# A change to a kernel

A Trainium2 kernel in Tile. Each change is traced through the code before it is run; then its result is given, and at the end why.

## The inputs

From the reference program:

~~~python
D_MODEL = 2048
BATCH = 1
SEQ = 256
DEPTH = 1
MIX_WIDTH = D_MODEL // 2
N_BRANCHES = 3
EPS = 1e-6
CHUNK = 128
GM_WIDTH = MIX_WIDTH
GM_GROUP_CH = 128
GM_GROUPS = GM_WIDTH // GM_GROUP_CH
S5_WIDTH = MIX_WIDTH
S5_GROUP_CH = 16
S5_GROUPS = S5_WIDTH // S5_GROUP_CH
S5_STATE = 64
DT_MIN = 1e-3
DT_MAX = 1e-1
SB_WIDTH = MIX_WIDTH
SB_HEAD_DIM = 128
SB_HEADS = SB_WIDTH // SB_HEAD_DIM
SB_BLOCK = 128
PROJ_COLS = 2 * GM_WIDTH + S5_WIDTH + 3 * SB_WIDTH + N_BRANCHES * D_MODEL
D_FF = 4 * D_MODEL
CHUNK_2 = 64
D_A = 768
K_A = 31
POOL_WINDOWS = (2, 4, 8, 16)
N_POOL_GROUPS = 4
POOL_GROUP = 128
D_B = N_POOL_GROUPS * POOL_GROUP
D_C = 768
K_C = 3
D_IN = 2 * D_A + D_B + 3 * D_C
N_BRANCH = 3
D_FF_2 = 4 * D_MODEL
_first_inputs = second_inputs
_narrow_inputs = second_inputs
_drawn_inputs = setup_inputs
def setup_inputs(seed=0):
    out = dict(first_inputs(seed))
    for name, value in second_inputs(seed + 1).items():
        if name != "x":
            out[name + "_2"] = value
    return out
def setup_inputs(seed=0):
    import zlib
    import numpy as np
    out = dict(_drawn_inputs(seed))
    spreads = {}
    factors = {'gm_norm_g': 3.339,
     's5_lambda_re': 64.0,
     's5_lambda_im': 30.184,
     's5_log_dt': 30.168,
     's5_b_re': 42.136,
     's5_b_im': 42.216,
     's5_c_re': 41.984,
     's5_c_im': 41.72,
     's5_b_glu': 29.852}
    for name, (base, spread) in spreads.items():
        noise = np.random.default_rng([zlib.crc32(name.encode()), seed]).standard_normal(out[name].shape)
        drawn = base * np.exp(spread * noise) if base else spread * noise
        out[name] = __import__('jax').numpy.asarray(drawn.astype(out[name].dtype))
    for name, factor in factors.items():
        out[name] = (out[name] * factor).astype(out[name].dtype)
    return out
~~~

## The kernel

This version passes the check below. Parts that the changes do not touch are left out, as marked.

~~~python
import math
from contextlib import ExitStack
import numpy as np
import concourse.bass as bass
import concourse.tile as tile
from concourse import mybir
from concourse._compat import with_exitstack
F32 = mybir.dt.float32
F32R = mybir.dt.float32r
I32 = mybir.dt.int32
AF = mybir.ActivationFunctionType
ALU = mybir.AluOpType
PSUM = bass.MemoryType.PSUM
P = 128
T = 256
D = 2048
EPS = 1e-6
WIDE = ("gg", "ao", "bo", "co", "s5", "q", "k", "v", "wo", "mi", "mo", "o2", "up", "dn")
DEBUG = True
KT = D // P
SLOTS = 8
UW = SLOTS * P
UNIT_NS = SLOTS * 325
VEC = [
    ("g1", 16), ("b_gate", 48), ("gm_g", 8), ("lre", 32), ("lim", 32), ("ldt", 32),
    ("s5_d", 8), ("b_glu", 8), ("g2", 16), ("gf", 16), ("gmix", 16), ("b_gate2", 48),
    ("b_glu2", 12), ("wdwa", 186), ("bdwa", 6), ("lng", 6), ("lnb", 6), ("pscale", 4),
    ("wdwc", 18), ("gmlp", 16), ("gfin", 16),
]
VOFF = {}
_o = 0
for _n, _w in VEC:
    VOFF[_n] = _o
    _o += _w
VECW = _o
CST = [("ident", 128), ("tri", 128), ("ones", 128), ("mask", 384), ("causal", 128), ("poolr", 64)]
COFF = {}
_o = 0
for _n, _w in CST:
    COFF[_n] = _o
    _o += _w
CSTW = _o
POOL_W = (2, 4, 8, 16)
def plan():
    units = []
    def full(arr, col, key, kt=KT, k0=0):
        s = [(arr, k0 + k, col, key) for k in range(kt)]
        for i in range(0, kt, SLOTS):
            units.append(s[i:i + SLOTS])
    for m in range(8):
        full("w_in", 16 + m, ("s5", m))
    for m in range(8):
        full("w_in", 8 + m, ("gv", m))
    for h in range(8):
        full("w_in", 24 + h, ("q", h))
        full("w_in", 32 + h, ("k", h))
        full("w_in", 40 + h, ("v", h))
    for m in range(8):
        full("w_in", m, ("gu", m))
    def gate(n, m):
        full("w_in", 48 + 16 * n + m, ("ga%d" % n, m))
    for m in range(2):
        gate(0, m)
        gate(2, m)
    for m in range(16):
        if m >= 1 and m + 1 < 16:
            gate(0, m + 1)
            gate(2, m + 1)
        full("br0", m, ("br0", m), 8)
        full("br2", m, ("br2", m), 8)
    for m in range(3):
        gate(1, m)
    for m in range(8):
        full("w_glu", m, ("glu", m), 8)
    for m in range(16):
        if m >= 3:
            gate(1, m)
        full("br1", m, ("br1", m), 8)
    for m in range(16):
        full("w_out", m, ("wo", m))
    for f in range(2):
        for m in range(32):
            full("w_mlp_in", 32 * f + m, ("mi%d" % f, m))
        for m in range(16):
            full("w_mlp_out", m, ("mo%d" % f, m), 32, 32 * f)
    for j in range(6):
        full("w_in_2", 6 + j, ("zg", j))
        full("w_in_2", j, ("zv", j))
    for j in range(6):
        full("w_in_2", 22 + j, ("gc", j))
        full("w_in_2", 28 + j, ("xv", j))
        full("w_in_2", 16 + j, ("gb", j))
    for j in range(4):
        full("w_in_2", 12 + j, ("zb", j))
    flat = []
    def more(arr, col, key, kt):
        flat.extend((arr, k, col, key) for k in range(kt))
    def gates2(m):
        more("w_gate_2", 16 + m, ("gg1", m), KT)
        more("w_gate_2", 32 + m, ("gg2", m), KT)
    gates2(0)
    for m in range(16):
        if m + 1 < 16:
            gates2(m + 1)
        more("b_out", m, ("bo", m), 4)
        more("c_out", m, ("co", m), 6)
    more("w_gate_2", 0, ("gg0", 0), KT)
    for m in range(16):
        if m + 1 < 16:
            more("w_gate_2", m + 1, ("gg0", m + 1), KT)
        more("a_out", m, ("ao", m), 6)
    units += [flat[i:i + SLOTS] for i in range(0, len(flat), SLOTS)]
    for m in range(16):
        full("w_o_2", m, ("o2", m))
    for f in range(2):
        for m in range(32):
            full("w_up_2", 32 * f + m, ("up%d" % f, m))
        for m in range(16):
            full("w_down_2", m, ("dn%d" % f, m), 32, 32 * f)
    return units
def wide(key):
    return key[0][:2] in WIDE
class Body:
    def __init__(self, ctx, tc, wts, xT, vec, cst, bcmp, bpad, cpad, gmw, gmb, wgrp, out):
        self.ctx, self.tc, self.nc = ctx, tc, tc.nc
        self.wts, self.xT, self.vecd, self.cstd = wts, xT, vec, cst
        self.bcmp, self.bpad, self.cpad, self.gmw, self.gmb, self.wgrpd, self.out = bcmp, bpad, cpad, gmw, gmb, wgrp, out
        self.units = plan()
        self.vcost, self.acost, self.vlast = 0.0, 0.0, None
        self.late = []
        self.bgs = []
        self.n = 0
        self.pending = []
        self.names = 0
    def nm(self, s):
        self.names += 1
        return "%s_%d" % (s, self.names)
    def vadd(self, out, rate, fixed, *ins):
        n = 1
        for d in out.shape[1:]:
            n *= d
        self.vcost += n * rate + fixed
        if any(not isinstance(a, float) and a.tensor.name == self.vlast for a in ins):
            self.vcost += 125
        self.vlast = out.tensor.name
    def tt(self, out, a, b, op):
        self.nc.vector.tensor_tensor(out=out, in0=a, in1=b, op=op)
        self.vadd(out, 1.04, 70, a, b)
    def mul(self, out, a, b):
        self.tt(out, a, b, ALU.mult)
    def add(self, out, a, b):
        self.tt(out, a, b, ALU.add)
    def sub(self, out, a, b):
        self.tt(out, a, b, ALU.subtract)
    def ts(self, out, a, s1, op0, s2=None, op1=None):
        if op1 is None:
            self.nc.vector.tensor_scalar(out, a, s1, None, op0=op0)
        else:
            self.nc.vector.tensor_scalar(out, a, s1, s2, op0=op0, op1=op1)
        self.vadd(out, 0.52, 130, a)
    def stt(self, out, a, s, b, op0, op1):
        self.nc.vector.scalar_tensor_tensor(out=out, in0=a, scalar=s, in1=b, op0=op0, op1=op1)
        self.vadd(out, 1.04, 130, a, b)
    def aadd(self, out, fixed):
        n = 1
        for d in out.shape[1:]:
            n *= d
        self.acost += n * 0.83 + fixed
    def act(self, out, in_, func, **kw):
        self.nc.scalar.activation(out=out, in_=in_, func=func, **kw)
        self.aadd(out, 200 + 95 * sum(not isinstance(v, float) for v in kw.values()))
    def cp(self, out, in_):
        self.nc.scalar.copy(out, in_)
        self.aadd(out, 100)
    def mm(self, out, lhsT, rhs, start=True, stop=True):
        self.nc.tensor.matmul(out, lhsT, rhs, start=start, stop=stop)
    def tp(self, out, in_):
        self.nc.tensor.transpose(out, in_, self.C("ident"))
    def V(self, name, i=0, w=1):
        o = VOFF[name] + i
        return self.vec[:, o:o + w]
    def C(self, name):
        o = COFF[name]
        return self.cst[:, o:o + dict(CST)[name]]
    def b1(self, nm="b1"):
        if nm in ("zg", "pl", "va", "lo") and self.phlb is not None:
            return self.pc.tile([P, T], F32, tag="b1b", name=self.nm(nm), bufs=10)
        return self.pb1.tile([P, T], F32, tag="b1", name=self.nm(nm), bufs=self.nb1)
    def take(self, what, n=1):
        while self.free[what] < n:
            yield 1
        self.free[what] -= n
    def give(self, what, n=1):
        self.free[what] += n
    def bps(self):
        yield from self.take("bg")
        return self.pps.tile([P, 512], F32, tag="bg", name=self.nm("bg"), bufs=4)
    def hl(self, which="hl"):
        pool, n = (self.phl, self.nhl) if which == "hl" else (self.phlb, 16)
        return pool.tile([P, 2 * T], F32R, tag=which, name=self.nm(which), bufs=n)
    def hl_parts(self, v, which="hl", scale=None):
        t = self.hl(which)
        hi, lo = t[:, 0:T], t[:, T:2 * T]
        if scale is None:
            self.cp(hi, v)
            return t, lambda: self.sub(lo, v, hi.bitcast(F32))
        self.act(hi, v, AF.Copy, scale=scale)
        return t, lambda: self.stt(lo, v, scale, hi.bitcast(F32), ALU.mult, ALU.subtract)
    def to_hl(self, v, which="hl", scale=None):
        t, low = self.hl_parts(v, which, scale)
        self.late.append(low)
        return t
    def hl_gen(self, v, which="hl", scale=None):
        t, low = self.hl_parts(v, which, scale)
        yield 1
        low()
        return t
    def spawn(self, gen, last=False):
        self.bgs.append([gen, 0, last])
        self.bgs.sort(key=lambda e: e[2])
    def run_bg(self, credit, acredit=1e9, force=False, only=None):
        v0, a0 = self.vcost, self.acost
        for e in list(self.bgs):
            if only is not None and e[2] != only:
                continue
            while force or (e[1] <= self.n and self.vcost - v0 < credit and self.acost - a0 < acredit):
                try:
                    r = next(e[0])
                except StopIteration:
                    self.bgs.remove(e)
                    break
                if r:
                    e[1] = self.n + r
                    break
        return self.vcost - v0, self.acost - a0
    def need(self, d, k):
        i = 0
        while k not in d:
            if i == 0 and DEBUG:
                print("forced", k, "at unit", self.n)
            i += 1
            assert i < 2000, k
            self.run_bg(0, force=True, only=False if i < 300 else None)
        return d[k]
    def tokens(self, *src):
        ps = yield from self.bps()
        for i, x in enumerate(src):
            for h in range(2):
                self.mm(ps[:, 2 * i + h:2 * i + h + 1], x[:, 128 * h:128 * h + 128], self.C("ones")[:, 0:1])
        return ps[:, 0:2 * len(src)]
    def warm(self, func):
        t = self.ptk.tile([P, 4], F32, tag="warm", name=self.nm("wm"), bufs=1)
        self.nc.vector.memset(t, 1.0)
        self.act(t, t, func)
    def tok(self, n=2):
        return self.ptk.tile([P, 4], F32, tag="tk", name=self.nm("tk"), bufs=12)[:, 0:n]
    def rsqrt(self, v):
        t, y = self.tok(), self.tok()
        self.act(t, v, AF.Sqrt)
        yield 0
        self.nc.vector.reciprocal(y, t)
        self.vcost += 100
        for _ in range(2):
            self.mul(t, y, y)
            self.stt(t, t, -0.5, v, ALU.mult, ALU.mult)
            self.stt(y, t, 1.5, y, ALU.add, ALU.mult)
        return y
    def spread(self, y):
        ps = yield from self.bps()
        for h in range(2):
            self.mm(ps[:, 128 * h:128 * h + 128], y[:, h:h + 1].to_broadcast([P, P]), self.C("ident"))
        return ps[:, 0:T]
    def spread_sb(self, y, nm):
        ps = yield from self.spread(y)
        yield 1
        r = self.b1(nm)
        self.cp(r, ps)
        self.give("bg")
        return r
    def rstd(self, src, n, nm="r"):
        ps = yield from self.tokens(src)
        yield 1
        v = self.tok()
        self.ts(v, ps, 1.0 / n, ALU.mult, EPS, ALU.add)
        self.give("bg")
        y = yield from self.rsqrt(v)
        yield 1
        r = yield from self.spread_sb(y, nm)
        return r
    def ss_feed(self, key, v, first, scale=None):
        kw = {} if scale is None else {"scale": scale}
        if first:
            self.SS[key] = self.b1("ss")
            self.act(self.SS[key], v, AF.Square, **kw)
        else:
            t = self.b1("sq")
            self.act(t, v, AF.Square, **kw)
            self.late.append(lambda: self.add(self.SS[key], self.SS[key], t))
    def norm_gen(self, key, n=D):
        if key != "x":
            yield 1
        self.R[key] = yield from self.rstd(self.SS[key], n)
    def load(self, n):
        if n >= len(self.units):
            return
        t = self.pw.tile([P, UW], F32, tag="raw", name=self.nm("raw"), bufs=4)
        self.nc.sync.dma_start(out=t, in_=self.wts[n])
        self.raws[n] = t
    def split_hi(self, n):
        if n >= len(self.units):
            return
        raw = self.raws[n]
        hi = self.pw.tile([P, UW], F32R, tag="hi", name=self.nm("hi"), bufs=3)
        lo = self.pw.tile([P, UW], F32R, tag="lo", name=self.nm("lo"), bufs=3)
        self.nc.scalar.copy(hi, raw)
        self.w[n] = (hi, lo)
    def split_lo(self, n):
        if n >= len(self.units):
            return
        hi, lo = self.w[n]
        self.nc.vector.tensor_tensor(out=lo, in0=self.raws.pop(n), in1=hi.bitcast(F32), op=ALU.subtract)
        self.vlast = None
    def split(self, n):
        self.split_hi(n)
        self.split_lo(n)
    def matmuls(self, n):
        hi, lo = self.w.pop(n)
        for s, (_, k, _, key) in enumerate(self.units[n]):
            if key not in self.ps:
                self.ps[key] = [self.pps.tile([P, 2 * T], F32, tag="mm", name=self.nm("mm"), bufs=4), 0]
            ps, done = self.ps[key]
            total = self.total[key]
            x = self.rhs(key, k)
            wh, wl = hi[:, s * P:(s + 1) * P], lo[:, s * P:(s + 1) * P]
            last = done == total - 1
            if wide(key):
                self.mm(ps, wh, x, start=(done == 0), stop=False)
                self.mm(ps[:, T:2 * T], wl, x[:, 0:T], start=False, stop=last)
            else:
                self.mm(ps[:, 0:T], wh, x[:, 0:T], start=(done == 0), stop=False)
                self.mm(ps[:, 0:T], wh, x[:, T:2 * T], start=False, stop=False)
                self.mm(ps[:, 0:T], wl, x[:, 0:T], start=False, stop=last)
            self.ps[key][1] = done + 1
            if done == total - 1:
                self.pending.append((key, ps))
                del self.ps[key]
    def rhs(self, key, k):
        g = key[0]
        if g in ("s5", "q", "k", "v", "gv", "gu", "ga0", "ga1", "ga2"):
            return self.h1[k]
        if g == "br0":
            return self.need(self.ya, k)
        if g == "br2":
            return self.need(self.yc, k)
        if g == "br1":
            return self.yb[k]
        if g == "glu":
            return self.need(self.g5h, k)
        if g in ("wo", "o2"):
            return self.mg[k]
        if g[:2] in ("mi", "up"):
            return self.h2[k]
        if g[:2] in ("mo", "dn"):
            return self.ff[k % 32]
        if g in ("zg", "zv", "gc", "xv", "gb", "zb", "gg0", "gg1", "gg2"):
            return self.h3[k]
        return self.need({"ao": self.za, "bo": self.zb, "co": self.zc}[g], k)
    def take_low(self, key, ps):
        if not wide(key) or key[0][:2] in ("mo", "dn", "wo", "o2"):
            return None
        t = self.b1("lo")
        self.cp(t, ps[:, T:2 * T])
        return t
    def evac(self, key, ps, low):
        g, m = key
        if low is not None:
            self.add(low, low, ps[:, 0:T])
            ps = low
        elif not wide(key):
            ps = ps[:, 0:T]
        getattr(self, "ev_" + g.rstrip("0123456789") if g not in ("s5", "o2") else "ev_" + g)(g, m, ps)
    def scale_ready(self, key):
        g = key[0]
        if g in ("s5", "q", "k", "v", "gv", "gu", "ga0", "ga1", "ga2"):
            return "x" in self.R
        if g[:2] in ("mi", "up"):
            return {"mi": "h2", "up": "h4"}[g[:2]] in self.R
        if g[0] == "z" or g[:2] in ("gc", "xv", "gb", "gg"):
            return "h3" in self.R
        return True
    def scaled(self, ps, r, nm):
        t = self.b1(nm)
        self.mul(t, ps, self.need(self.R, r))
        return t
    def add_both(self, x, ps):
        self.add(x, x, ps[:, 0:T])
        self.add(x, x, ps[:, T:2 * T])
    def ev_s5(self, g, m, ps):
        r = self.need(self.R, "x")
        self.mul(self.u5[:, m].rearrange("p (i c) -> p c i", c=64), ps.rearrange("p (c i) -> p c i", i=4),
                 r.rearrange("p (c i) -> p c i", i=4))
        self.s5_ready = m + 1
    def ev_q(self, g, m, ps):
        self.qkv[g, m] = self.scaled(ps, "x", "q")
    ev_k = ev_q
    def ev_v(self, g, m, ps):
        self.ev_q(g, m, ps)
        self.spawn(self.attention(m))
    def ev_gv(self, g, m, ps):
        t = self.gv[m] = self.scaled(ps, "x", "gv")
        self.act(t, t, AF.Gelu_apprx_tanh)
        self.ss_feed("gm", t, m == 0)
        if m == 7:
            self.spawn(self.gmlp())
    def ev_gu(self, g, m, ps):
        t = self.scaled(ps, "x", "gu")
        self.act(t, t, AF.Gelu_apprx_tanh)
        self.gu[m] = t
    def ev_ga(self, g, m, ps):
        t = self.scaled(ps, "x", "sg")
        self.act(t, t, AF.Sigmoid, bias=self.V("b_gate", 16 * int(g[2]) + m))
        self.sg[g[2], m] = t
    def ev_br(self, g, m, ps):
        t = self.sg.pop((g[2], m))
        self.mul(t, t, ps)
        if g == "br0":
            self.pm[m] = t
        elif g == "br2":
            self.add(self.pm[m], self.pm[m], t)
            if m == 15:
                self.br_done = True
        else:
            if m == 0:
                self.phase2()
            p = self.pm.pop(m)
            self.add(t, t, p)
            self.mg[m] = self.to_hl(t, "hlb")
    def ev_glu(self, g, m, ps):
        t = self.b1("glu")
        self.act(t, ps, AF.Sigmoid, bias=self.V("b_glu", m))
        y = self.b1("yb")
        self.mul(y.rearrange("p (c i) -> p i c", i=4), t.rearrange("p (i c) -> p i c", c=64),
                 self.u5[:, m].rearrange("p (i c) -> p i c", c=64))
        self.yb[m] = self.to_hl(y)
    def prefetch_x(self, m):
        if m % 4:
            return
        t = self.pc.tile([P, 4, T], F32, tag="x1", name=self.nm("x1"), bufs=4)
        self.nc.gpsimd.dma_start(out=t, in_=self.xT[:, m:m + 4, :])
        for j in range(4):
            self.x1[m + j] = t[:, j]
        self.x1g[m // 4] = t
    def ev_wo(self, g, m, ps):
        x = self.x1[m]
        self.add_both(x, ps)
        self.h2[m] = self.to_hl(x, "hl", self.V("g2", m))
        self.ss_feed("h2", x, m == 0)
        if m == 15:
            self.spawn(self.norm_gen("h2"))
    def ff_feed(self, r, m, ps):
        t = self.b1("ff")
        self.stt(t, ps, 0.0, self.need(self.R, r), ALU.max, ALU.mult)
        self.act(t, t, AF.Square)
        self.ff[m] = self.to_hl(t, "hl" if m < 16 else "hlb")
    def ev_mi(self, g, m, ps):
        self.ff_feed("h2", m, ps)
    def ev_mo(self, g, m, ps):
        x = self.x1[m]
        self.add_both(x, ps)
        if g == "mo1":
            self.h3[m] = self.to_hl(x, "hl", self.gfm[:, m:m + 1])
            self.ss_feed("n1", x, m == 0)
            self.ss_feed("n2", x, m == 0, self.V("gf", m))
            if m == 15:
                self.spawn(self.norm_mid())
    def norm_mid(self):
        yield 1
        ps = yield from self.tokens(self.SS["n1"], self.SS["n2"])
        yield 1
        va, vb = self.tok(), self.tok()
        self.ts(va, ps[:, 0:2], 1.0 / D, ALU.mult, EPS, ALU.add)
        self.ts(vb, va, EPS, ALU.mult)
        self.stt(vb, ps[:, 2:4], 1.0 / D, vb, ALU.mult, ALU.add)
        self.give("bg")
        rb = yield from self.rsqrt(vb)
        yield 1
        self.R["h3"] = yield from self.spread_sb(rb, "rb")
        ra = yield from self.rsqrt(va)
        yield 1
        ra = yield from self.spread_sb(ra, "ra")
        for m in range(16):
            x = self.x1[m]
            self.stt(x, x, self.V("gf", m), ra, ALU.mult, ALU.mult)
            yield 0
        self.y_ready[0] = True
    def ev_zg(self, g, m, ps):
        t = self.scaled(ps, "h3", "zg")
        self.act(t, t, AF.Sigmoid, bias=self.V("b_glu2", 6 + m))
        self.sg["z", m] = t
    def ev_zv(self, g, m, ps):
        t = self.scaled(ps, "h3", "zv")
        u = self.pad("ua", 30)
        self.stt(u[:, 30:30 + T], t, self.V("b_glu2", m), self.sg.pop(("z", m)), ALU.add, ALU.mult)
        self.spawn(self.conv_a(m, u), True)
    def pad(self, nm, w):
        t = self.pc.tile([P, 30 + T], F32, tag="pad", name=self.nm(nm), bufs=8)
        self.nc.gpsimd.memset(t[:, 0:w], 0.0)
        return t
    def conv_a(self, j, u):
        a = self.b1("va")
        self.ts(a, u[:, 0:T], self.V("wdwa", 31 * j), ALU.mult, self.V("bdwa", j), ALU.add)
        yield 0
        for k in range(1, 31):
            self.stt(a, u[:, k:k + T], self.V("wdwa", 31 * j + k), a, ALU.mult, ALU.add)
            yield 0
        self.va[j] = a
        if len(self.va) == 6:
            self.spawn(self.lnorm())
    def lnorm(self):
        s = self.b1("s")
        self.add(s, self.va[0], self.va[1])
        for j in range(2, 6):
            self.add(s, s, self.va[j])
            yield 0
        yield 2
        ps = yield from self.tokens(s)
        yield 1
        mu = self.tok()
        self.ts(mu, ps, 1.0 / 768, ALU.mult)
        self.give("bg")
        yield 1
        mu = yield from self.spread_sb(mu, "mu")
        yield 1
        for j in range(6):
            self.sub(self.va[j], self.va[j], mu)
            yield 0
        for j in range(6):
            t = self.b1("sq")
            self.act(t, self.va[j], AF.Square)
            yield 1
            if j:
                self.add(s, s, t)
            else:
                s = t
        yield 2
        r = yield from self.rstd(s, 768)
        yield 1
        for j in range(6):
            self.mul(self.va[j], self.va[j], r)
            yield 0
            if j % 2:
                self.spawn(self.silu(j - 1))
                self.spawn(self.silu(j))
    def silu(self, j):
        yield 1
        v, t, y = self.va[j], self.b1("t"), self.b1("y")
        self.act(t, v, AF.Sigmoid, scale=self.V("lng", j), bias=self.V("lnb", j))
        self.ts(y, v, self.V("lng", j), ALU.mult, self.V("lnb", j), ALU.add)
        yield 1
        self.mul(y, y, t)
        yield 1
        self.za[j] = yield from self.hl_gen(y)
    def ev_gc(self, g, m, ps):
        self.sg[g, m] = self.scaled(ps, "h3", "gc")
    def ev_xv(self, g, m, ps):
        t = self.scaled(ps, "h3", "xv")
        u = self.pad("uc", 2)
        self.mul(u[:, 2:2 + T], t, self.sg.pop(("gc", m)))
        self.sg["uc", m] = u
    def ev_gb(self, g, m, ps):
        t = self.scaled(ps, "h3", "gb")
        self.spawn(self.conv_c(m, self.sg.pop(("uc", m)), t))
    def conv_c(self, j, u, gb):
        a = self.b1("vc")
        self.ts(a, u[:, 0:T], self.V("wdwc", 3 * j), ALU.mult)
        for k in (1, 2):
            self.stt(a, u[:, k:k + T], self.V("wdwc", 3 * j + k), a, ALU.mult, ALU.add)
        yield 0
        self.mul(a, a, gb)
        self.zc[j] = yield from self.hl_gen(a)
    def ev_zb(self, g, m, ps):
        u = self.pad("ub", 16)
        self.mul(u[:, 16:16 + T], ps, self.need(self.R, "h3"))
        self.spawn(self.pool_b(m, u))
    def pool_b(self, j, u):
        w = POOL_W[j]
        cur, step = u, 1
        while step < w:
            nxt = self.pc.tile([P, 30 + T], F32, tag="pad", name=self.nm("pl"), bufs=8)
            lo = 2 * step - 1
            self.add(nxt[:, lo:16 + T], cur[:, lo:16 + T], cur[:, lo - step:16 + T - step])
            cur, step = nxt, 2 * step
            yield 0
        s = cur[:, 16:16 + T]
        self.mul(s[:, 0:16], s[:, 0:16], self.C("poolr")[:, 16 * j:16 * j + 16])
        t = self.b1("pl")
        self.stt(t, s, 1.0 / w, u[:, 16:16 + T], ALU.mult, ALU.subtract)
        yield 2
        ps = (yield from self.bps())[:, 0:T]
        self.mm(ps, self.wgrp[:, j, :], t)
        yield 1
        self.zb[j] = yield from self.hl_gen(ps, "hl", self.V("pscale", j))
        self.give("bg")
    def ev_gg(self, g, m, ps):
        t = self.scaled(ps, "h3", "gg")
        self.act(t, t, AF.Sigmoid, bias=self.V("b_gate2", 16 * int(g[2]) + m))
        self.sg[g[2], m] = t
    def ev_bo(self, g, m, ps):
        t = self.sg.pop(("1", m))
        self.mul(t, t, ps)
        self.pm[m] = t
    def ev_co(self, g, m, ps):
        t = self.sg.pop(("2", m))
        self.mul(t, t, ps)
        self.add(self.pm[m], self.pm[m], t)
    def ev_ao(self, g, m, ps):
        t = self.sg.pop(("0", m))
        self.mul(t, t, ps)
        self.add(t, t, self.pm.pop(m))
        self.mg[m] = self.to_hl(t, "hlb")
    def ev_o2(self, g, m, ps):
        self.need(self.y_ready, 0)
        x = self.x1[m]
        self.add_both(x, ps)
        self.h2[m] = self.to_hl(x, "hl", self.V("gmlp", m))
        self.ss_feed("h4", x, m == 0)
        if m == 15:
            self.spawn(self.norm_gen("h4"))
    def ev_up(self, g, m, ps):
        self.ff_feed("h4", m, ps)
    def ev_dn(self, g, m, ps):
        x = self.x1[m]
        self.add_both(x, ps)
        if g == "dn1":
            self.ss_feed("fin", x, m == 0)
            if m == 0:
                self.warm(AF.Sqrt)
            self.act(x, x, AF.Copy, scale=self.V("gfin", m))
            if m == 15:
                self.spawn(self.final())
    def final(self):
        ps = yield from self.tokens(self.SS["fin"])
        v = self.tok()
        self.ts(v, ps, 1.0 / D, ALU.mult, EPS, ALU.add)
        y = yield from self.rsqrt(v)
        ps = yield from self.spread(y)
        r = self.b1("r")
        self.cp(r, ps)
        sent = 0
        for m in range(16):
            x = self.x1[m]
            if m % 3 == 2:
                self.nc.gpsimd.tensor_tensor(out=x, in0=x, in1=r, op=ALU.mult)
            else:
                self.mul(x, x, ps)
            if m in (0, 1, 3, 7, 11, 15):
                q = self.nc.scalar if m in (1, 7, 15) else self.nc.sync
                q.dma_start(out=self.out[:, sent:m + 1, :], in_=self.x1g[m // 4][:, sent % 4:m % 4 + 1, :])
                sent = m + 1
    def attention(self, h):
        q, k, v = (self.qkv.pop((g, h)) for g in "qkv")
        yield from self.take("at", 3)
        zp = yield from self.bps()
# ... lines 664 to 669 left out
        def at(nm):
            return self.pa.tile([P, 384], F32, tag="at", name=self.nm(nm), bufs=6)
# ... lines 672 to 706 left out
    def gmlp(self):
        while not self.us_done:
            yield 1
        wb = self.pa.tile([P, 2, 8, 128], F32, tag="gu", name="gmw", bufs=1)
# ... lines 711 to 723 left out
    def gm_pair(self, i, w, b):
# ... lines 725 to 731 left out
        vs = self.pa.tile([P, 512], F32, tag="wt", name=self.nm("gms"), bufs=2)
# ... lines 733 to 740 left out
        ts = []
# ... lines 742 to 770 left out
    def s5_tables(self):
        st = self.pa.tile([P, 10, 32], F32, tag="st", name="st", bufs=1)
        sti = self.pa.tile([P, 32], I32, tag="sti", name="sti", bufs=1)
        self.AR = self.pa.tile([P, 11, 32], F32, tag="AR", name="AR", bufs=1)
        self.AI = self.pa.tile([P, 11, 2, 32], F32, tag="AI", name="AI", bufs=1)
        self.K = self.pa.tile([P, 2, 32], F32, tag="K", name="K", bufs=1)
# ... lines 777 to 806 left out
        AR, AI = self.AR, self.AI
# ... lines 808 to 813 left out
        are, aim = AR[:, 0, :], AI[:, 0, 1, :]
# ... lines 815 to 844 left out
    def s5(self):
        yield from self.s5_tables()
        AR, AI, u5 = self.AR, self.AI, self.u5
        kb = [self.pa.tile([P, 3, P], F32, tag="kb", name=self.nm("kb"), bufs=2) for _ in range(2)]
        for t in kb:
            self.nc.gpsimd.memset(t, 0.0)
        def T(i):
            return self.pa.tile([P, 512], F32, tag="T%d" % i, name=self.nm("T"), bufs=1)
        E, US = None, None
# ... lines 854 to 866 left out
        for half in range(2):
            ts = slice(16 * half, 16 * half + 16)
            AB = self.pa.tile([P, 2, 16, 4, 16], F32, tag="AB", name=self.nm("AB"), bufs=1)
            Bc = self.pa.tile([P, 2, 16, 16], F32, tag="Cq", name=self.nm("Bc"), bufs=1)
# ... lines 871 to 882 left out
            if half == 0:
# ... lines 884 to 886 left out
                US = self.pa.tile([P, 16, 2, 64], F32, tag="gu", name="US", bufs=1)
# ... lines 888 to 895 left out
                E = self.pa.tile([P, 2, 32, 65], F32, tag="S", name="E", bufs=1)
# ... lines 897 to 899 left out
            for j in range(5):
# ... lines 901 to 910 left out
                if j < 4:
                    yield from self.take("wt")
                    W = self.pa.tile([P, 512], F32, tag="wt", name=self.nm("wt"), bufs=2)
# ... lines 914 to 925 left out
        V = E[:, :, :, 1:65].rearrange("p r t (b j) -> p r t b j", j=8)
# ... lines 927 to 947 left out
        for qd in range(4):
            sl = slice(8 * qd, 8 * qd + 8)
            C = self.pa.tile([P, 2, 8, 32], F32, tag="Cq", name=self.nm("Cq"), bufs=1)
            B = self.pa.tile([P, 2, 8, 32], F32, tag="Bq", name=self.nm("Bq"), bufs=1)
            self.nc.gpsimd.dma_start(out=C, in_=self.cpad[:, qd])
            self.nc.gpsimd.dma_start(out=B, in_=self.bpad[:, qd])
            CA = self.pa.tile([P, 4, 2, 8, 32], F32, tag="AB", name=self.nm("CA"), bufs=1)
# ... lines 955 to 990 left out
            for bl in range(2):
# ... lines 992 to 1000 left out
                for ri in range(2):
                    for i in range(3):
                        for q in range(4):
                            self.mm(ps[pp[q], 64 * i:64 * i + 64], CA[:, i + 1, ri, 4 * bl + q, :],
                                    E[:, ri, 4 * m + q, 0:64], False, ri == 1 and i == 2)
                yield 1
                self.stt(u5[:, m], u5[:, m], self.V("s5_d", m), ps, ALU.mult, ALU.add)
# ... lines 1008 to 1013 left out
        lows = []
        for m in range(8):
            t, low = self.hl_parts(u5[:, m])
            lows.append((m, t, low))
        yield 1
        for m, t, low in lows:
            low()
            self.g5h[m] = t
            yield 0
    def phase2(self):
        while self.bgs:
            self.run_bg(0, force=True)
        self.ctx_a.close()
        self.phlb = self.ctx.enter_context(self.tc.tile_pool(name="hlb", bufs=1))
        self.pc = self.ctx.enter_context(self.tc.tile_pool(name="pc", bufs=1))
        self.wgrp = self.pc.tile([P, 4, 128], F32, tag="wgrp", name="wgrp", bufs=1)
        self.nc.gpsimd.dma_start(out=self.wgrp, in_=self.wgrpd)
        self.gfm = self.pc.tile([P, 16], F32, tag="gfm", name="gfm", bufs=1)
        self.mul(self.gfm, self.V("gf", 0, 16), self.V("gmix", 0, 16))
    def start(self):
        nc = self.nc
        xs = self.pa.tile([P, 16, T], F32, tag="S", name="xs", bufs=1)
        nc.scalar.dma_start(out=self.vec[:, 0:16], in_=self.vecd[:, 0:16])
        self.warm(AF.Sqrt)
        for i in range(4):
            nc.sync.dma_start(out=xs[:, 4 * i:4 * i + 4, :], in_=self.xT[:, 4 * i:4 * i + 4, :])
            if i in (0, 2):
                self.load(i // 2)
        for i in range(2, 4):
            self.load(i)
        nc.sync.dma_start(out=self.vec[:, 16:], in_=self.vecd[:, 16:])
        nc.sync.dma_start(out=self.cst, in_=self.cstd)
        self.h1 = {}
        ss = [self.pa.tile([P, 4, T], F32, tag=g, name=self.nm("sq"), bufs=1) for g in ("gu", "AB")]
        ss += [self.u5[:, 0:4], self.u5[:, 4:8]]
        def feed(i):
            for k in range(4 * i, 4 * i + 4):
                self.h1[k], low = self.hl_parts(xs[:, k, :], "hl", self.V("g1", k))
                low()
        def square(i):
            self.act(ss[i], xs[:, 4 * i:4 * i + 4, :], AF.Square)
        feed(0)
        self.split(0)
        feed(1)
        feed(2)
        self.split(1)
        feed(3)
        def gen():
            for i in range(4):
                square(i)
            yield 1
            self.add(ss[0], ss[0], ss[1])
            self.add(ss[2], ss[2], ss[3])
            s = ss[0]
            self.add(s, s, ss[2])
            self.add(s[:, 0:2], s[:, 0:2], s[:, 2:4])
            self.SS["x"] = self.b1("ss")
            self.add(self.SS["x"], s[:, 0, :], s[:, 1, :])
            yield 2
            yield from self.norm_gen("x")
            self.spawn(self.s5(), True)
        self.spawn(gen())
    def run(self):
        ctx, tc, nc = self.ctx, self.tc, self.nc
        self.nb1, self.nhl = 27, 32
        cp = ctx.enter_context(tc.tile_pool(name="const", bufs=1))
        self.pw = ctx.enter_context(tc.tile_pool(name="w", bufs=1))
        self.pb1 = ctx.enter_context(tc.tile_pool(name="b1", bufs=1))
        self.phl = ctx.enter_context(tc.tile_pool(name="hl", bufs=1))
        self.ptk = ctx.enter_context(tc.tile_pool(name="tk", bufs=1))
        self.pps = ctx.enter_context(tc.tile_pool(name="ps", bufs=1, space=PSUM))
        self.ctx_a = ExitStack()
        self.phlb = None
        self.pa = self.ctx_a.enter_context(tc.tile_pool(name="pa", bufs=1))
        self.u5 = self.pa.tile([P, 8, T], F32, tag="u5", name="u5", bufs=1)
        self.vec = cp.tile([P, VECW], F32, name="vec")
        self.cst = cp.tile([P, CSTW], F32, name="cst")
        self.raws, self.w, self.ps = {}, {}, {}
        self.R, self.SS = {}, {}
        self.free = {"bg": 4, "at": 6, "wt": 2}
        self.total = {}
        for u in self.units:
            for s in u:
                self.total[s[3]] = self.total.get(s[3], 0) + 1
        for d in ("qkv", "gv", "gu", "sg", "pm", "ya", "yb", "yc", "g5h", "mg", "x1", "x1g", "h2",
                  "h3", "ff", "va", "za", "zb", "zc", "y_ready"):
            setattr(self, d, {})
        self.s5_ready = 0
        self.us_done = False
        self.br_done = False
        N = len(self.units)
        first = {}
        for i, u in enumerate(self.units):
            first.setdefault(u[0][3], i)
        with tc.manual_schedule():
            self.start()
            self.load(4)
            self.load(5)
            credit = acredit = 0.0
            for n in range(N):
                self.n = n
                self.load(n + 6)
                v0, a0 = self.vcost, self.acost
                ready = []
                while self.pending and (self.scale_ready(self.pending[0][0]) or len(self.pending) >= 3):
                    key, ps = self.pending.pop(0)
                    ready.append((key, ps, self.take_low(key, ps)))
                self.split_hi(n + 2)
                for e in ready:
                    self.evac(*e)
                self.split_lo(n + 2)
                late, self.late = self.late, []
                for f in late:
                    f()
                if n + 4 < N:
                    k = self.units[n + 4][0][3]
                    if k[0] == "wo" and first[k] == n + 4:
                        self.prefetch_x(k[1])
                self.matmuls(n)
                credit = min(credit + UNIT_NS - 1135 - (self.vcost - v0), 3000.0)
                acredit = min(acredit + UNIT_NS - 950 - (self.acost - a0), 3000.0)
                if credit > 0 and acredit > 0:
                    v, a = self.run_bg(credit, acredit)
                    credit, acredit = credit - v, acredit - a
            self.n = N
            for key, ps in self.pending:
                self.evac(key, ps, self.take_low(key, ps))
            for f in self.late:
                f()
            while self.bgs:
                self.n += 1
                self.run_bg(1e9)
@with_exitstack
def tile_kernel(ctx, tc, *aps):
    Body(ctx, tc, *aps).run()
def _pcol(a):
    return np.asarray(a).reshape(-1, P).T
def _layout(i):
    f = np.float32
    g = lambda n: np.asarray(i[n])
    W = {
        "w_in": g("w_in")[0], "br0": g("w_branch")[0, 0], "br1": g("w_branch")[0, 1], "br2": g("w_branch")[0, 2],
        "w_glu": g("s5_w_glu")[0], "w_out": g("w_out")[0], "w_mlp_in": g("w_mlp_in")[0],
        "w_mlp_out": g("w_mlp_out")[0], "w_in_2": g("w_in_2")[0], "w_gate_2": g("w_gate_2")[0],
# ... lines 1158 to 1160 left out
    units = plan()
    wts = np.empty((len(units), P, UW), f)
    for n, u in enumerate(units):
        for s, (a, k, m, _) in enumerate(u):
            wts[n, :, s * P:(s + 1) * P] = W[a][k * P:(k + 1) * P, m * P:(m + 1) * P]
    xT = np.ascontiguousarray(g("x")[0].reshape(T, KT, P).transpose(2, 1, 0))
    def states(a):
        return a.reshape(32, 2, 64).transpose(1, 2, 0).reshape(P, 32)
    ldt = np.repeat(g("s5_log_dt")[0][:, None], 64, axis=1)
    cols = {
        "g1": _pcol(g("norm1_g")), "b_gate": _pcol(g("b_gate")), "gm_g": _pcol(g("gm_norm_g")),
# ... lines 1172 to 1175 left out
        "wdwa": g("w_dw_a_2")[0].reshape(31, 6, P).transpose(2, 1, 0).reshape(P, 186),
        "bdwa": _pcol(g("b_dw_a_2")), "lng": _pcol(g("ln_g_a_2")), "lnb": _pcol(g("ln_b_a_2")),
        "pscale": _pcol(g("pool_scale_2")),
        "wdwc": g("w_dw_c_2")[0].reshape(3, 6, P).transpose(2, 1, 0).reshape(P, 18),
        "gmlp": _pcol(g("g_mlp_2")), "gfin": _pcol(g("g_final_2")),
    }
    vec = np.concatenate([cols[n] for n, _ in VEC], axis=1)
    s = np.arange(P)
    upper = (s[:, None] < s[None, :]).astype(f)
    poolr = np.ones((4, 16), f)
    for j, w in enumerate(POOL_W):
        poolr[j] = w / np.minimum(np.arange(1, 17), w).astype(f)
    cc = {
        "ident": np.eye(P, dtype=f), "tri": upper.T, "ones": np.ones((P, P), f),
        "mask": np.concatenate([upper, np.ones((P, P), f), upper], axis=1),
        "causal": (s[:, None] <= s[None, :]).astype(f),
        "poolr": np.broadcast_to(poolr.reshape(1, 64), (P, 64)),
    }
    cst = np.concatenate([cc[n] for n, _ in CST], axis=1)
    def pad(w):
        o = np.zeros((2, 64, 4, 2, 8, 2, 16), f)
        for gg in range(2):
            o[gg, :, :, :, :, gg] = w[gg]
        return o.reshape(P, 4, 2, 8, 32)
    bs = np.stack([g("s5_b_re")[0], g("s5_b_im")[0]]).reshape(2, 32, 2, 64, 16).transpose(2, 3, 0, 1, 4)
    cs = np.stack([g("s5_c_re")[0], g("s5_c_im")[0]]).reshape(2, 32, 2, 16, 64).transpose(2, 4, 0, 1, 3)
    quarters = lambda w: w.reshape(2, 64, 2, 4, 8, 16).transpose(0, 1, 3, 2, 4, 5)
    bcmp = bs.reshape(P, 2, 2, 16, 16).transpose(0, 2, 1, 3, 4)
    bpad, cpad = pad(quarters(bs)), pad(quarters(cs))
    return [
        ("wts", wts), ("xT", xT), ("vec", vec), ("cst", cst), ("bcmp", bcmp), ("bpad", bpad), ("cpad", cpad),
        ("gmw", g("gm_w_s")[0].transpose(2, 0, 1)), ("gmb", g("gm_b_s")[0]),
        ("wgrp", g("w_pool_grp_2")[0].transpose(1, 0, 2)),
    ]
def kernel(**inputs):
# ... lines 1211 to 1214 left out
    for name, a in _layout(inputs):
        a = np.ascontiguousarray(a)
        arrays["in_" + name] = a
        args.append(nc.dram_tensor("in_" + name, a.shape, mybir.dt.from_np(a.dtype), kind="ExternalInput").ap())
    args.append(nc.dram_tensor("out_0", (P, KT, T), F32, kind="ExternalOutput").ap())
# ... lines 1220 to 1225 left out
~~~

## The check

Each version is built for the chip and then run in the instruction-level simulator with its race detector on. The run must end, and the outputs must be finite and agree with the reference within bounds. A version can fail by a data race, a semaphore race, a deadlock, NaN or inf, wrong values, a read of memory that it has not written, or a refusal by the build. The simulator fills memory that was never written with NaN and refuses most reads of bytes that still belong to an earlier tile. Tile gives a tile its slot at its first write; tiles of one tag take their slots in the order in which the code first writes them, while other ready work may be reordered; a deadlock over slots is found when the kernel is built. The race detector takes semaphore waits and drains, with what follows from them, as order. Queue order serves between TensorE's matmuls and transposes, except in the row-tile case below; on another engine it does not order a compute instruction's write after an earlier compute instruction's read, whatever the distance. It also counts as data races, when nothing orders them, two engines on one PSUM bank and 32-partition quadrant, reads included; two matmuls from different row tiles of one tiling mode into one bank and quadrant; and two Pool instructions in which different Q7 cores both read or both write the same 16 partitions, the cores being counted from each operand's start partition. A wait on an engine's compute instruction covers its earlier compute instructions. Most reads of SBUF or PSUM bytes last written under another tensor's name are refused, padding included.

## Change 1, to the kernel above

~~~diff
--- before.py
+++ after.py
@@ -15,7 +15,8 @@
 T = 256
 D = 2048
 EPS = 1e-6
-WIDE = ("gg", "ao", "bo", "co", "s5", "q", "k", "v", "wo", "mi", "mo", "o2", "up", "dn")
+WIDE = ("zg","zv","zb","gc","xv", "gg", "ao", "bo", "co", "s5", "q", "k", "v", "wo", "mi", "mo", "o2", "up", "dn")
+SHORT = ("s5", "zv", "zb", "ao", "bo", "co", "br0", "br1", "br2", "glu")
 DEBUG = True
 KT = D // P
 SLOTS = 8
@@ -47,8 +48,10 @@
         s = [(arr, k0 + k, col, key) for k in range(kt)]
         for i in range(0, kt, SLOTS):
             units.append(s[i:i + SLOTS])
-    for m in range(8):
-        full("w_in", 16 + m, ("s5", m))
+    for b in range(0, 8, 4):
+        for k0 in (0, 8):
+            for m in range(b, b + 4):
+                full("w_in", 16 + m, ("s5", m), 8, k0)
     for m in range(8):
         full("w_in", 8 + m, ("gv", m))
     for h in range(8):
@@ -368,11 +371,12 @@
     def take_low(self, key, ps):
         if not wide(key) or key[0][:2] in ("mo", "dn", "wo", "o2"):
             return None
-        t = self.b1("lo")
+        t = self.b1("zg" if key[0] == "zg" else "lo" if key[0] in SHORT else "b1")
         self.cp(t, ps[:, T:2 * T])
         return t
     def evac(self, key, ps, low):
         g, m = key
+        self.low = low
         if low is not None:
             self.add(low, low, ps[:, 0:T])
             ps = low
@@ -389,7 +393,7 @@
             return "h3" in self.R
         return True
     def scaled(self, ps, r, nm):
-        t = self.b1(nm)
+        t = self.b1(nm) if self.low is None else self.low
         self.mul(t, ps, self.need(self.R, r))
         return t
     def add_both(self, x, ps):
@@ -1035,15 +1039,14 @@
         xs = self.pa.tile([P, 16, T], F32, tag="S", name="xs", bufs=1)
         nc.scalar.dma_start(out=self.vec[:, 0:16], in_=self.vecd[:, 0:16])
         self.warm(AF.Sqrt)
-        for i in range(4):
-            nc.sync.dma_start(out=xs[:, 4 * i:4 * i + 4, :], in_=self.xT[:, 4 * i:4 * i + 4, :])
-            if i in (0, 2):
-                self.load(i // 2)
-        for i in range(2, 4):
-            self.load(i)
-        nc.sync.dma_start(out=self.vec[:, 16:], in_=self.vecd[:, 16:])
-        nc.sync.dma_start(out=self.cst, in_=self.cstd)
         self.h1 = {}
+        for what in ("x", 0, "x", 1, "x", 2, "x", 3):
+            if what == "x":
+                i = len(self.h1)
+                nc.sync.dma_start(out=xs[:, 4 * i:4 * i + 4, :], in_=self.xT[:, 4 * i:4 * i + 4, :])
+                self.h1[i] = None
+            else:
+                self.load(what)
         ss = [self.pa.tile([P, 4, T], F32, tag=g, name=self.nm("sq"), bufs=1) for g in ("gu", "AB")]
         ss += [self.u5[:, 0:4], self.u5[:, 4:8]]
         def feed(i):
@@ -1055,24 +1058,27 @@
         feed(0)
         self.split(0)
         feed(1)
-        feed(2)
         self.split(1)
-        feed(3)
-        def gen():
-            for i in range(4):
-                square(i)
-            yield 1
+        def early():
+            feed(3)
+            square(0)
+            square(1)
+        def middle():
+            square(2)
+            square(3)
             self.add(ss[0], ss[0], ss[1])
             self.add(ss[2], ss[2], ss[3])
+        def total():
             s = ss[0]
             self.add(s, s, ss[2])
             self.add(s[:, 0:2], s[:, 0:2], s[:, 2:4])
             self.SS["x"] = self.b1("ss")
             self.add(self.SS["x"], s[:, 0, :], s[:, 1, :])
-            yield 2
+            self.spawn(gen())
+        def gen():
             yield from self.norm_gen("x")
             self.spawn(self.s5(), True)
-        self.spawn(gen())
+        self.hooks = {0: lambda: feed(2), 1: early, 2: middle, 3: total}
     def run(self):
         ctx, tc, nc = self.ctx, self.tc, self.nc
         self.nb1, self.nhl = 27, 32
@@ -1108,6 +1114,8 @@
         with tc.manual_schedule():
             self.start()
             self.load(4)
+            nc.sync.dma_start(out=self.cst, in_=self.cstd)
+            nc.sync.dma_start(out=self.vec[:, 16:], in_=self.vecd[:, 16:])
             self.load(5)
             credit = acredit = 0.0
             for n in range(N):
@@ -1129,6 +1137,8 @@
                     k = self.units[n + 4][0][3]
                     if k[0] == "wo" and first[k] == n + 4:
                         self.prefetch_x(k[1])
+                if n in self.hooks:
+                    self.hooks.pop(n)()
                 self.matmuls(n)
                 credit = min(credit + UNIT_NS - 1135 - (self.vcost - v0), 3000.0)
                 acredit = min(acredit + UNIT_NS - 950 - (self.acost - a0), 3000.0)
~~~

### Trace

1. Hunks in order.
 - `WIDE` gains zg, zv, zb, gc, xv, so these keys use both halves of their "mm" bank. `SHORT` is new.
 - `plan` reorders the s5 units: four half-columns (k 0-7), then their k 8-15, twice.
 - `take_low` picks the pool by key: b1b (10 slots) for zg, zv, zb, ao, bo and co in phase 2, otherwise b1 (27 slots).
 - `evac` stores `self.low`, and `scaled` multiplies in place in that tile.
 - `start` issues x and raw 0-3 alternately. The `cst` and `vec[:, 16:]` loads move to after `self.load(4)`. feed(2), feed(3), the squares and the sums become hooks at units 0-3.

2. Is h1 complete when it is read? The placeholders `self.h1[i] = None` fill keys 0-3, and feed(0) overwrites them. Units 0-3 read k 0-7, from feed(0) and feed(1). Unit 4 first reads k 8, written by hook 0; k 12-15 come from hook 1. Each hook runs before `self.matmuls(n)`, so this closes.

3. Do four open accumulations fit? Units 0-3 open (s5,0) to (s5,3), filling the four "mm" slots; with four "bg" banks that makes eight. They finish in units 4-7. At n = 7 pending holds three entries, so (s5,0) is popped, and `ev_s5` calls `need(self.R, "x")`. Hook 3 spawned the generator for that. Unit 8 opens (s5,4) after (s5,0) is evacuated, and n = 8 pops the other three. Each group has its own bank, so one group's start flag clears no other group's bits; the Trainium skill's PSUM page puts the zero region at one bank. No fifth slot is needed early.

4. Are the moved loads written before use? `warm` needs no constant, feed uses `V("g1", k)` from columns 0-15, and `C("ones")` is first used by the generator spawned in hook 3. Both DMAs are emitted before the loop.

5. u5 as scratch: square(2) and square(3) write it at hook 2, and total reads it at hook 3. `ev_s5` first writes it at n = 7. xs (tag S) is last read at hook 2, before E takes that tag. This closes.

6. In-place scaling: `add(low, low, ps[:, 0:T])` then `mul(t, ps, R)` with t = ps = low. The operands coincide element for element and Tile orders the two. One PSUM input is used per instruction. `need` does not re-enter `evac`. gb is not in WIDE and takes the old path.

7. The wider keys lengthen DVE accounting. Each now pays one extra add of 336, and its multiply rereads the tile just written, +125, so 461 more. There are 12 z keys, 12 of gc and xv, and 4 zb: 28 × 461 ≈ 12900. This comes out of the credit that drives `conv_a`, which is spawned with `last` set.

8. Pads, 8 slots. One conv_a costs about 263 + 30 × 521 ≈ 15900. After the z zone (24 units × 1465 = 35160, less 6 × 2115, less about 11700 for `norm_mid`, its left-out lines not counted) about 0.7 of a conv is done: six ua live, plus one uc, gives 7. After the c zone about 2.2 are done: four ua, plus at most u, cur, nxt and the next ub, gives 8. This fits narrowly.

9. Slots of b1b: six va at most, with one or two each of zg, lo and pl, not all together. Within 10.

10. When does `lnorm` finish now? Conv work is about 95400 in all. Before the gates about 36300 is done (about 49200 without the change), leaving 59100. The gates part holds 672 slots, 84 units; each m takes 5.25 units and leaves about 4040 after gg, bo and co, so about 770 per unit. The last conv ends near unit 75 of that part, where without the change it would be near 58-60.

11. `lnorm` then has many nonzero yields: `yield 2`, tokens, spread, six squares with `yield 1`, `yield 2`, rstd. That is roughly 20 units, so the silus come near unit 98. But gg0(0) occupies units 84-85, gg0(1) units 86-87, and ao(0) starts at unit 88. There `rhs` runs `self.need(... self.za ..., k)`, which forces the background. Without the change the silus come near unit 81 and no force is needed.

12. Is a forced run safe for the b1 slots? Held at unit 88:
 - 16 tiles in `self.pm`, since the gg1 tiles come from `self.b1("b1")` and are popped only in `ev_ao`;
 - sg for gg0(0) and gg0(1), 2;
 - `R["h3"]`, still needed by later gg0 keys, 1.
 That is 19 of 27, so 8 are free.

13. Forced stepping: `while force or ...` advances each generator to its next nonzero yield. The rest of `lnorm` runs its six multiplies (`yield 0`) and spawns all six silus. The next pass takes each to its first `yield 1`. The pass after that has every silu do `v, t, y = self.va[j], self.b1("t"), self.b1("y")`, the Sigmoid and the `ts`, then `yield 1`. Names t and y are not in the b1b list, so 12 b1 tiles are first written before any `self.mul(y, y, t)`.

14. 19 + 12 = 31 against 27. Silu 4's t needs a ninth free slot. The first release is silu 0's t, after its multiply. That multiply stands in the DVE stream behind the later silus' `ts` writes, which also need slots. The pm tiles are freed only by ao evacuations, whose matmuls wait on za. Under `tc.manual_schedule()` the emitted order holds, so nothing frees a slot: a circular wait, found by the build.

15. Could the credit path avoid the force? It would need about ten units, roughly 7700, more credit than estimated. The unchanged schedule is itself tight (about four units ahead of ao), and the change takes 12900. Even unforced silus, five per unit under the 3000 cap on ACT credit, would want 10 slots with some 8 free.

16. Other left-out lines (attention, gm_pair, s5_tables and parts of s5) are not decisive here. No race, unwritten read or wrong arithmetic appeared. The forecast is a deadlock over the b1 slots when ao(0) forces the layer norm and its six silus while all of pm is live. The uncertainty lies in the credit estimate, not in the slot count.

Verdict before the run: it deadlocks (chance of passing: 35 in 100).

### Result

The version deadlocked.

~~~text
DeadlockException: Deadlock detected!
Tile y_3314_21079 (needed by I-21081, InstTensorScalarPtr from kernel.py::162) is waiting for a slot of tag 'b1' of pool 'b1' (bufs=27); all of that tag's slots are held by b1_2911_18726, b1_2932_18845, b1_2959_19012, b1_2982_19153, b1_3005_19294, b1_3028_19435, b1_3055_19602, b1_3078_19743, b1_3102_19885, b1_3124_20025, b1_3151_20192, b1_3174_20333, b1_3198_20473, b1_3224_20615, b1_3257_20793, b1_3285_20945, b1_3294_21003, rb_2595_16778, t_3305_21062, t_3307_21066, t_3309_21070, t_3311_21074, t_3313_21078, y_3306_21063, y_3308_21067, y_3310_21071, y_3312_21075.
Tile raw_3315_21082 (needed by I-21083, InstDMACopy from kernel.py::310) is waiting for a slot of tag 'raw' of pool 'w' (bufs=4); all of that tag's slots are held by raw_3284_20943, raw_3289_20972, raw_3293_21001, raw_3300_21034.
If the tiles on a line above must be live at the same time, raise bufs= for their tag or give some of them another tag.
  line 1230, in kernel: with tile.TileContext(nc) as tc:
~~~

## Trying a fix

Step 15's closing sentence holds: five silus (t_3305 to y_3314) want ten b1 slots; 17 b1 tiles and rb_2595 leave nine, so y_3314 waits. raw_3315 follows. Step 14's forced timing is unneeded. Repair: y in va[j], dead after the ts, sparing b1 and delaying nothing.

~~~diff
--- before.py
+++ after.py
@@ -558,5 +558,5 @@
     def silu(self, j):
         yield 1
-        v, t, y = self.va[j], self.b1("t"), self.b1("y")
+        v, t, y = self.va[j], self.b1("t"), self.va[j]
         self.act(t, v, AF.Sigmoid, scale=self.V("lng", j), bias=self.V("lnb", j))
         self.ts(y, v, self.V("lng", j), ALU.mult, self.V("lnb", j), ALU.add)
~~~

Six silus now take at most six b1 slots: 18 + 6 = 24 of 27, and about 25 if they run beside two gg0 tiles. The Sigmoid reads va[j] before the in-place ts, and Tile orders that pair. The six va tiles stay in b1b longer, leaving four of ten slots for lo tiles, which should suffice. The remaining risk is a fault in the start hooks or a later phase that the build had not reached. Chance of passing: 82 in 100.

The patched version passed the check.

The pass confirms that one b1 tile per silu is enough, with the whole change kept; the patched version was not run on a chip. The patch cures the fault. "delaying nothing" is false: va tiles stay in b1b longer, and the `ts` that overwrites `v` must now wait for the Sigmoid that reads it, so their overlap is given up.

## Why change 1 failed

The rule, from the message and Tile's slot allocation, is that a first write waits for a free slot; if every release stands behind that write in the ordered code, the wait never ends. Here the multiplies that would release the t tiles, and the later subtractions in `hl_gen` that would release the y tiles, come after the waiting `ts` on VectorE.

The silu lines also stand in the passing kernel. Their likely protection there was timing: without the wider keys' cost of about 12900, the silus came earlier, with fewer gates live (not run).

On a chip. The build stops while the instructions are being ordered, so no program exists and nothing reaches a chip.

The trace in hindsight. The resource was right, but the main trigger was wrong: these silus were not forced. Step 15's fallback, "five per unit under the 3000 cap", decided the case.

False:
- Step 11, "the silus come near unit 98": the name order puts them likely at unit 83 of that part, before ao(0) at 88.
- Step 13, "every silu": five started, not six.
- Step 14, "19 + 12 = 31": 18 + 10 = 28. The t of silu 4, which that step has waiting, got the ninth slot, and its y lacked a tenth.
- Step 15, "some 8 free": nine.
- Step 16, "ao(0) forces": unforced. "not in the slot count": the count missed too, with 31 for 28.

Step 10's "The last conv ends near unit 75" was too late as well: with roughly 20 units of `lnorm` before silus at unit 83, the last conv likely ended near unit 63. Step 11's "near unit 81" for the silus without the change, and step 15's "about four units ahead of ao", rest on the same estimate and were likely too late too. Step 8's "its left-out lines not counted" is false, since `norm_mid` is printed in full. The start-up reordering passed in the patched version.

To carry over. When a change adds cost to the engine that paces background generators, recount the pool slots at the later point where they now run: the tiles already held, plus every tile that one scheduling pass can open before its first release.
